# A change to a kernel

A Trainium2 kernel in Tile. Each change is traced through the code before it is run; then its result is given, and at the end why.

## The inputs

From the reference program:

~~~python
D_MODEL = 1024
BATCH = 1
SEQ = 256
DEPTH = 2
GRID_W = 64
CTX_LEN = 256
HEAD_DIM = 64
N_MIXERS = 4
GROUP_W = D_MODEL // N_MIXERS
MIX_W = N_MIXERS * GROUP_W
A_HEADS = GROUP_W // HEAD_DIM
A_KV_HEADS = A_HEADS // 2
WINDOW = 128
WIN_BLOCK = 128
B_HEADS = GROUP_W // HEAD_DIM
NB_ROWS = 8
NB_COLS = 16
NB_KEY_COLS = 2 * NB_COLS
CONV_W = 3
D_HEADS = GROUP_W // HEAD_DIM
SCAN_CHUNK = 64
LB_FLOOR = 1e-20
ROPE_THETA = 10000.0
AXIS_DIM = HEAD_DIM // 2
PEER_HEADS = 8
PEER_NKEYS = 128
PEER_EXPERTS = PEER_NKEYS * PEER_NKEYS
PEER_DQ = D_MODEL // 4
PEER_TOPK = 16
PEER_TOKEN_BLOCK = 128
N_MOD = 6
EPS = 1e-6
MASK_VALUE = -1e30
SPLIT_SIZES = (A_HEADS * HEAD_DIM, A_KV_HEADS * HEAD_DIM, A_KV_HEADS * HEAD_DIM,
               B_HEADS * HEAD_DIM, B_HEADS * HEAD_DIM, B_HEADS * HEAD_DIM,
               GROUP_W, GROUP_W, GROUP_W,
               GROUP_W, GROUP_W, GROUP_W, GROUP_W, GROUP_W)
IN_W = sum(SPLIT_SIZES)
_drawn_inputs = setup_inputs
def setup_inputs(seed: int = 0) -> dict:
    key = jax.random.key(seed)
    ks = jax.random.split(key, 21)
    nrm = lambda k, shape, s: jax.random.normal(k, shape, jnp.float32) * s
    return {
        'x': nrm(ks[0], (BATCH, SEQ, D_MODEL), 1.0),
        'c': nrm(ks[1], (BATCH, D_MODEL), 1.0),
        'ctx': nrm(ks[2], (BATCH, CTX_LEN, D_MODEL), 1.0),
        'c_ctx': nrm(ks[3], (D_MODEL,), 1.0),
        'w_mod': nrm(ks[4], (DEPTH, D_MODEL, N_MOD * D_MODEL), 0.5 * D_MODEL ** -0.5),
        'b_mod': nrm(ks[5], (DEPTH, N_MOD * D_MODEL), 0.02),
        'norm_mix': 1.0 + nrm(ks[6], (DEPTH, D_MODEL), 0.02),
        'norm_ffn': 1.0 + nrm(ks[7], (DEPTH, D_MODEL), 0.02),
        'w_in': nrm(ks[8], (DEPTH, D_MODEL, IN_W), D_MODEL ** -0.5),
        'conv_w': nrm(ks[9], (DEPTH, CONV_W, GROUP_W), CONV_W ** -0.5),
        'attn_sink': nrm(ks[10], (DEPTH, A_HEADS), 0.5),
        'na_rpb': nrm(ks[11], (DEPTH, B_HEADS, 2 * NB_ROWS - 1, 2 * NB_COLS - 1), 0.1),
        'lb_logits': nrm(ks[12], (DEPTH, GROUP_W), 0.5),
        'group_norm': 1.0 + nrm(ks[13], (DEPTH, MIX_W), 0.02),
        'w_out': nrm(ks[14], (DEPTH, MIX_W, D_MODEL), MIX_W ** -0.5),
        'peer_wq': nrm(ks[15], (DEPTH, D_MODEL, PEER_HEADS * PEER_DQ), D_MODEL ** -0.5),
        'peer_k1': nrm(ks[16], (DEPTH, PEER_NKEYS, PEER_DQ // 2), (PEER_DQ // 2) ** -0.5),
        'peer_k2': nrm(ks[17], (DEPTH, PEER_NKEYS, PEER_DQ // 2), (PEER_DQ // 2) ** -0.5),
        'peer_u': nrm(ks[18], (DEPTH, PEER_EXPERTS, D_MODEL), D_MODEL ** -0.5),
        'peer_v': nrm(ks[19], (DEPTH, PEER_EXPERTS, D_MODEL), PEER_HEADS ** -0.5),
        'final_norm': 1.0 + nrm(ks[20], (D_MODEL,), 0.02),
    }
def setup_inputs(seed=0):
    import zlib
    import numpy as np
    out = dict(_drawn_inputs(seed))
    spreads = {}
    factors = {'norm_mix': 4.002,
     'norm_ffn': 4.656,
     'attn_sink': 8.0,
     'na_rpb': 8.0,
     'group_norm': 4.936,
     'final_norm': 2.962}
    for name, (base, spread) in spreads.items():
        noise = np.random.default_rng([zlib.crc32(name.encode()), seed]).standard_normal(out[name].shape)
        drawn = base * np.exp(spread * noise) if base else spread * noise
        out[name] = jnp.asarray(drawn.astype(out[name].dtype))
    for name, factor in factors.items():
        out[name] = (out[name] * factor).astype(out[name].dtype)
    return out
~~~

## The kernel

This version passes the check below. Parts that the changes do not touch are left out, as marked.

~~~python
import math
from contextlib import ExitStack
import numpy as np
import concourse.bass as bass
import concourse.tile as tile
from concourse import mybir
F32 = mybir.dt.float32
F32R = mybir.dt.float32r
BF16 = mybir.dt.bfloat16
I32 = mybir.dt.int32
U32 = mybir.dt.uint32
U8 = mybir.dt.uint8
AF = mybir.ActivationFunctionType
ALU = mybir.AluOpType
AX = mybir.AxisListType
PSUM = bass.MemoryType.PSUM
DRAM = bass.MemoryType.DRAM
P = 128
D = 1024
KT = 8
C = 256
T = 512
DEPTH = 2
EPS = 1e-6
NEG = -1e30
LOG_FLOOR = math.log(1e-20)
NE = 128
NHEAD = 8
TOPK = 16
SIZES = (256, 128, 128, 256, 256, 256, 256, 256, 256, 256, 256, 256, 256, 256)
NAMES = ("aq", "ak", "av", "bq", "bk", "bv", "cx", "cb", "cc", "dq", "zf", "zb", "di", "dg")
SLABS = ("dq", "zf", "zb", "di", "aq", "akv", "bq", "bk", "bv", "cx", "cc", "cb", "dg")
LEVELS = (64, 32, 16, 8, 4, 2, 1)
REGIONS = ((0, 1, 16), (1, 2, 8), (2, 4, 5), (4, 8, 3), (8, 16, 1))
NCAND = sum((a1 - a0) * nb for a0, a1, nb in REGIONS)
NSP0 = 48
NSP1 = 48
def _columns():
    start = dict(zip(NAMES, np.cumsum((0,) + SIZES[:-1]).tolist()))
    cols = {n: np.arange(start[n], start[n] + s) for n, s in zip(NAMES, SIZES)}
    heads = cols["aq"].reshape(4, 64)
    cols["aq"] = heads[[0, 2, 1, 3]].reshape(-1)
    cols["akv"] = np.concatenate([cols["ak"], cols["av"]])
    return np.concatenate([cols[n] for n in SLABS])
def _constants():
# ... lines 46 to 75 left out
    out["iota"] = np.tile(np.arange(P, dtype=np.float32), (P, 1))
    return out
def _rpb_index():
    qc = np.arange(64)
    win0 = np.clip(qc - 8, 0, 48)
    kc = np.arange(64)
    ok = (kc[None, :] >= win0[:, None]) & (kc[None, :] < win0[:, None] + 16)
    dcol = np.clip(kc[None, :] - qc[:, None], -15, 15) + 15
    r = np.arange(4)
    drow = r[None, :] - r[:, None] + 7
    return drow, dcol, ok
# ... lines 87 to 115 left out
class Kernel:
    def __init__(self, tc, A, out, dbg=None):
        self.tc, self.nc, self.A, self.out = tc, tc.nc, A, out
        self.dbg = dbg or (lambda *a: None)
        self.n = 0
    def nm(self, s):
        self.n += 1
        return f"{s}_{self.n}"
    def t(self, pool, shape, dt=F32, tag=None, bufs=None):
        kw = {} if bufs is None else {"bufs": bufs}
        return pool.tile(shape, dt, tag=tag, name=self.nm(tag), **kw)
    def split(self, pool, src, shape, tag, bufs, low="gpsimd", high="scalar"):
        nc = self.nc
        h = self.t(pool, shape, F32R, tag + "H", bufs)
        lo = self.t(pool, shape, F32R, tag + "L", bufs)
        if high == "scalar":
            nc.scalar.activation(h, src, AF.Copy)
        else:
            nc.vector.tensor_copy(h, src)
        e = nc.gpsimd if low == "gpsimd" else nc.vector
        e.tensor_tensor(lo, src, h.bitcast(F32), op=ALU.subtract)
        return h, lo
    def mm3(self, ps, lhs, rhs, start=True, stop=True, skip=False):
        nc = self.nc
        n = len(lhs)
        seq = [(lhs[k][m], rhs[k][0]) for k in range(n) for m in range(2)] + [(lhs[k][0], rhs[k][1]) for k in range(n)]
        for m, (x, y) in enumerate(seq):
            nc.tensor.matmul(ps, x, y, start=start and m == 0, stop=stop and m == len(seq) - 1, skip_group_check=skip)
# ... lines 144 to 160 left out
    def consts_late(self, pool):
        nc, A = self.nc, self.A
        m = self.t(pool, [P, len(LEVELS) + 1, P], I32, tag="lm32", bufs=1)
        nc.sync.dma_start(m, A["lmask"])
        nc.vector.tensor_copy(self.lmask, m)
        for n in ("cmask", "cos", "sin", "amask", "iota"):
            nc.sync.dma_start(getattr(self, n), A[n])
        nc.vector.tensor_scalar(self.iota128, self.iota, 128.0, None, op0=ALU.mult)
    def silu_c(self, pool):
        nc = self.nc
        c = self.t(pool, [P, KT, 2], tag="cvec")
        nc.sync.dma_start(c, self.A["cT"])
        a = self.t(pool, [P, KT, 2], tag="cv1")
        l1 = self.t(pool, [P, KT, 2], tag="cv2")
        self.sc = self.t(pool, [P, KT, 2], tag="silu_c")
        self.sigmoid(a, l1, c)
        nc.vector.tensor_tensor(self.sc, c, a, op=ALU.mult)
    def sigmoid(self, out, tmp, z, tmp2=None):
        nc = self.nc
        nc.scalar.activation(tmp, z, AF.Abs)
        nc.scalar.activation(tmp, tmp, AF.Exp, scale=-1.0)
        nc.scalar.activation(tmp, tmp, AF.Ln, bias=self.one)
        nc.vector.scalar_tensor_tensor(out, z, 0.0, tmp, op0=ALU.min, op1=ALU.subtract)
        nc.scalar.activation(out, out, AF.Exp)
    def silu_rows(self, pool, pspool, tag):
        nc = self.nc
        rows = self.t(pool, [P, 2, D], tag="silu_rows", bufs=1)
        for v in range(2):
            for h in range(2):
                ps = self.t(pspool, [P, 4, P], tag=tag)
                for k in range(4):
                    nc.tensor.matmul(ps[:, k, :], self.sc[:, h * 4 + k, v:v + 1].to_broadcast([P, P]), self.ident,
                                     start=True, stop=True)
                nc.scalar.activation(rows[:, v, h * 512:h * 512 + 512], ps.rearrange("p k n -> p (k n)"), AF.Copy)
        return rows
    def mod_rows(self, l, m, d, modt, rows, pool, tag, bufs, streams=(0, 1)):
        nc = self.nc
        w = self.t(pool, [P, D], tag=tag, bufs=bufs)
        nc.sync.dma_start(w, self.A["w_modT"][l, m, d])
        for v in streams:
            j = self.t(pool, [P, D], BF16, tag="modj", bufs=1)
            nc.vector.tensor_tensor_reduce(j, w, rows[:, v, :], 1.0, self.bmod[l][:, m, d:d + 1],
                                           op0=ALU.mult, op1=ALU.add, accum_out=modt[:, m, d, v:v + 1])
    def mod_first(self, modt, pool, pspool):
# ... lines 205 to 218 left out
    def fold_norm(self, modt, m, norm, v=0):
        self.nc.vector.scalar_tensor_tensor(modt[:, m, :, v:], modt[:, m, :, v:], 1.0,
                                            norm.unsqueeze(2).to_broadcast([P, KT, 2 - v]), op0=ALU.add, op1=ALU.mult)
    def rstd_from(self, out, ps, n, eng=None):
        nc = self.nc
        nc.scalar.activation(out, ps, AF.Ln, scale=1.0 / n, bias=self.eps)
        nc.scalar.activation(out, out, AF.Exp, scale=-0.5)
    def norm_mod(self, lo, modt, msc, msh, hp, wp, psp, tag):
# ... lines 227 to 235 left out
        H = self.t(hp, [P, KT, T], F32R, tag=tag + "H", bufs=1)
        L = self.t(hp, [P, KT, T], F32R, tag=tag + "L", bufs=1)
# ... lines 238 to 247 left out
    def w_slab(self, pool, src):
        nc = self.nc
        w = self.t(pool, [P, KT, P], tag="wraw", bufs=3)
        nc.sync.dma_start(w, src)
        return self.split(pool, w, [P, KT, P], "w", 2)
    def proj(self, w, hx, lo, psp):
        ps = self.t(psp, [P, T], tag="mm")
        self.mm3(ps[:, lo:], [(w[0][:, k, :], w[1][:, k, :]) for k in range(KT)],
                 [(hx[0][:, k, lo:], hx[1][:, k, lo:]) for k in range(KT)])
        return ps
    def hgrn_lb(self, pool):
        nc = self.nc
        V = nc.vector
# ... lines 261 to 289 left out
    def gates(self, l, z, ct, k_out, G_out, rev, pool):
        nc = self.nc
        V, S = nc.vector, nc.scalar
# ... lines 293 to 317 left out
    def hgrn(self, l, q, k, G, di, pool, psp, opool):
# ... lines 319 to 364 left out
        for n, s in enumerate(LEVELS + (0,)):
            KB = self.t(pool, [P, 2, T], tag="big", bufs=6)
            QB = self.t(pool, [P, 2, T], tag="big", bufs=6)
            if s == 0:
                Gp.tensor_tensor(KB[:, :, lo:], k[0][:, :, lo:], k[1][:, :, lo:], op=ALU.add)
                Q = q
            else:
# ... lines 372 to 388 left out
                V.tensor_tensor(QB[:, :, lo:], QB[:, :, lo:], q[:, :, lo:], op=ALU.mult)
                Q = QB
            for t0 in range(lo // P, 4, 2):
                for hh in range(2):
                    pg = self.t(psp, [P, 2, 2, P], tag="sc")
                    r = slice(hh * 64, hh * 64 + 64)
                    for tt in range(2):
                        c = slice((t0 + tt) * P, (t0 + tt + 1) * P)
                        for ct in range(2):
                            nc.tensor.matmul(pg[:, tt, ct, :], KB[r, ct, c], Q[r, ct, c], start=True, stop=True)
                    dst = at[:, hh, t0:t0 + 2].rearrange("p a b t -> p (a b) t")
                    src = pg.rearrange("p a b t -> p (a b) t")
                    if n == 0:
                        S.activation(dst, src, AF.Copy)
                    else:
                        V.copy_predicated(dst, self.lmask[:, n].unsqueeze(1).to_broadcast([P, 4, P]), src)
        def o(tt, hh):
            po = self.t(psp, [P, 2, 64], tag="o")
            c = slice(tt * P, tt * P + P)
            r = slice(hh * 64, hh * 64 + 64)
            for ct in range(2):
                h = ct * 2 + hh
                terms = [(at[:, hh, tt, ct, :], di[:, tt, h * 64:h * 64 + 64])]
                for d in range(2):
                    if tt in states[d]:
                        terms.append((eG[d][r, ct, c], states[d][tt][r, ct, :]))
                for m, (x, y) in enumerate(terms):
                    nc.tensor.matmul(po[:, ct, :], x, y, start=m == 0, stop=m == len(terms) - 1)
            return po
        return o
    def attention(self, name, l, qT, kx, kc, v, heads, tt, y, pool, psp, mask=None, sink=None):
        nc = self.nc
        V, S = nc.vector, nc.scalar
        isctx = tt < 2
        n = C if isctx else T
        rm = self.t(pool, [P, 4], tag="rm", bufs=2)
        rs = self.t(pool, [P, 4], tag="rs", bufs=2)
        Pt = [self.t(pool, [P, 2, T], tag="big", bufs=6) for _ in range(2)]
        Pm = [Pt[h // 2][:, h % 2, :] for h in range(4)]
        src = []
        for h, (qi, ki, half, vc) in enumerate(heads):
            r = slice(half * 64, half * 64 + 64)
            ps = self.t(psp, [P, T], tag="sc")
            qa = qT[r, qi, tt * P:tt * P + P]
            if isctx:
                nc.tensor.matmul(ps[:, :C], qa, kc(ki)[r], start=True, stop=True)
                S.activation(Pm[h][:, :C], ps[:, :C], AF.Copy)
                V.tensor_reduce(rm[:, h:h + 1], ps[:, :C], axis=AX.X, op=ALU.max)
            else:
                nc.tensor.matmul(ps, qa, kx(ki)[r], start=True, stop=True)
                V.tensor_tensor_reduce(Pm[h], ps, mask(h), 1.0, -3.0e38, op0=ALU.add, op1=ALU.max,
                                       accum_out=rm[:, h:h + 1])
        if sink is not None:
            V.tensor_tensor(rm, rm, sink, op=ALU.max)
        nm = self.t(pool, [P, 4], tag="nm", bufs=2)
        V.tensor_scalar(nm, rm, -1.0, None, op0=ALU.mult)
        for h in range(4):
            S.activation(Pm[h][:, :n], Pm[h][:, :n], AF.Exp, bias=nm[:, h:h + 1], accum_out=rs[:, h:h + 1])
        if sink is not None:
            es = self.t(pool, [P, 4], tag="es", bufs=2)
            V.tensor_tensor(es, sink, rm, op=ALU.subtract)
            S.activation(es, es, AF.Exp)
            V.tensor_tensor(rs, rs, es, op=ALU.add)
        rz = self.t(pool, [P, 4], tag="rz", bufs=2)
        V.reciprocal(rz, rs)
        nk = n // P
        for h, (qi, ki, half, vc) in enumerate(heads):
            pt = self.t(psp, [P, 4, P], tag="tr")
            for c in range(nk):
                nc.tensor.transpose(pt[:, c, :], Pm[h][:, c * P:(c + 1) * P], self.ident)
            PT = self.t(pool, [P, 4, P], tag="PT", bufs=2)
            S.activation(PT[:, :nk], pt[:, :nk], AF.Copy)
            po = self.t(psp, [P, 64], tag="o")
            for c in range(nk):
                nc.tensor.matmul(po, PT[:, c, :], v[:, c, vc:vc + 64], start=c == 0, stop=c == nk - 1)
            V.tensor_scalar(y[:, tt, h * 64:h * 64 + 64], po, rz[:, h:h + 1], None, op0=ALU.mult)
    def group_out(self, l, g, y, tts, yT, pool, psp):
        nc = self.nc
        V, S = nc.vector, nc.scalar
        lo = tts[0]
        ss = self.t(pool, [P, 4], tag="ss", bufs=2)
        for tt in tts:
            j = self.t(pool, [P, 256], tag="junk", bufs=1)
            S.activation(j, y[:, tt, :], AF.Square, accum_out=ss[:, tt:tt + 1])
        rstd = self.t(pool, [P, 4], tag="rg", bufs=2)
        self.rstd_from(rstd[:, lo:], ss[:, lo:], 256)
        for tt in tts:
            V.tensor_scalar(y[:, tt, :], y[:, tt, :], rstd[:, tt:tt + 1], None, op0=ALU.mult)
        for ct in range(2):
            pt = self.t(psp, [P, T], tag="tr")
            for tt in tts:
                nc.tensor.transpose(pt[:, tt * P:(tt + 1) * P], y[:, tt, ct * P:(ct + 1) * P], self.ident)
            k = g * 2 + ct
            c = slice(lo * P, T)
            gn = self.gn[l][:, k:k + 1]
            S.activation(yT[0][:, k, c], pt[:, c], AF.Copy, scale=gn)
            V.scalar_tensor_tensor(yT[1][:, k, c], pt[:, c], gn, yT[0][:, k, c].bitcast(F32),
                                   op0=ALU.mult, op1=ALU.subtract)
    def mixers(self, l, modt, rest=None):
        nc, A, tc = self.nc, self.A, self.tc
        V, S, Gp = nc.vector, nc.scalar, nc.gpsimd
        last = l == DEPTH - 1
        lo = C if last else 0
        tts = list(range(lo // P, 4))
        with ExitStack() as es:
            hp = es.enter_context(tc.tile_pool(name=f"hp{l}", bufs=1))
            wp = es.enter_context(tc.tile_pool(name=f"wp{l}", bufs=2))
            fp = es.enter_context(tc.tile_pool(name=f"fp{l}", bufs=1))
            psp = es.enter_context(tc.tile_pool(name=f"ps{l}", bufs=2, space=PSUM))
            hx = self.norm_mod(0, modt, 1, 0, hp, fp, psp, "h")
            self.dbg(f"hH{l}", hx[0].bitcast(F32))
            self.dbg(f"hL{l}", hx[1].bitcast(F32))
            def feat(name, ct, lo):
                w = self.w_slab(wp, A["w_in"][l, SLABS.index(name) * 2 + ct])
                return self.proj(w, hx, lo, psp)
            def rows(name, dst, scale=1.0, lo=0):
                for ct in range(2):
                    ps = feat(name, ct, lo)
                    S.activation(dst[:, ct, lo:], ps[:, lo:], AF.Copy, scale=scale)
            def tokens(ps, lo, out):
                x = self.t(fp, [P, T], tag="t2", bufs=5)
                S.activation(x[:, lo:], ps[:, lo:], AF.Copy)
                pt = self.t(psp, [P, 4, P], tag="tr")
                for tt in range(lo // P, 4):
                    nc.tensor.transpose(pt[:, tt, :], x[:, tt * P:(tt + 1) * P], self.ident)
                if out is not None:
                    V.tensor_copy(out, pt)
                return pt
            q = self.t(fp, [P, 2, T], tag="dq")
            rows("dq", q, lo=lo)
            kd, Gd = [], []
            for d in range(2):
                kk = self.t(fp, [P, 2, T], tag=f"dk{d}")
                gg = self.t(fp, [P, 2, T], tag=f"dG{d}")
                for ct in range(2):
                    self.gates(l, feat(("zf", "zb")[d], ct, 0), ct, kk[:, ct, :], gg[:, ct, :], d == 1, fp)
                kd.append(kk)
                Gd.append(gg)
            di = self.t(fp, [P, 4, 256], tag="di")
            for ct in range(2):
                tokens(feat("di", ct, 0), 0, di[:, :, ct * P:(ct + 1) * P])
            self.dbg(f"dk0{l}", kd[0])
            self.dbg(f"dG0{l}", Gd[0])
            self.dbg(f"dG1{l}", Gd[1])
            of = self.hgrn(l, q, kd, Gd, di, fp, psp, fp)
            aq = self.t(fp, [P, 2, T], tag="aq")
            rows("aq", aq, 0.125, lo)
            ak = self.t(fp, [P, 1, T], tag="ak")
            S.activation(ak[:, 0, :], feat("akv", 0, 0), AF.Copy)
            av = self.t(fp, [P, 4, P], tag="av")
            tokens(feat("akv", 1, 0), 0, av)
            swap = [i ^ 16 for i in range(32)]
            for x in (aq[:, 0, C:], aq[:, 1, C:], ak[:, 0, C:]):
                sh = self.t(fp, [P, T], tag="t2", bufs=5)[:, :C]
                V.stream_shuffle(sh, x, mask=swap)
                Gp.tensor_tensor(sh, sh, self.sin, op=ALU.mult)
                V.tensor_tensor(x, x, self.cos, op=ALU.mult)
                V.tensor_tensor(x, x, sh, op=ALU.add)
            ya = self.t(fp, [P, 4, 256], tag="ya")
            ahead = [(0, 0, 0, 0), (1, 0, 0, 0), (0, 0, 1, 64), (1, 0, 1, 64)]
            for tt in tts:
                self.attention("a", l, aq, lambda ki: ak[:, ki, :], lambda ki: ak[:, ki, :C], av, ahead, tt, ya, fp, psp,
                               mask=lambda h: self.amask[:, tt - 2, :], sink=self.sink[l])
            u = self.t(fp, [P, 2, T], tag="big", bufs=6)
            yc = self.t(fp, [P, 2, T], tag="yc")
            rows("cx", u, lo=lo)
            for ct in range(2):
                ps = feat("cc", ct, lo)
                V.tensor_tensor(u[:, ct, lo:], u[:, ct, lo:], ps[:, lo:], op=ALU.mult)
                w = self.cw[l]
                V.tensor_scalar(yc[:, ct, lo:], u[:, ct, lo:], w[:, ct, 1:2], None, op0=ALU.mult)
                us = u[:, ct, lo:].rearrange("p (s t) -> p s t", t=C)
                ys = yc[:, ct, lo:].rearrange("p (s t) -> p s t", t=C)
                V.scalar_tensor_tensor(ys[:, :, 1:], us[:, :, :C - 1], w[:, ct, 0:1], ys[:, :, 1:],
                                       op0=ALU.mult, op1=ALU.add)
                V.scalar_tensor_tensor(ys[:, :, :C - 1], us[:, :, 1:], w[:, ct, 2:3], ys[:, :, :C - 1],
                                       op0=ALU.mult, op1=ALU.add)
            for ct in range(2):
                ps = feat("cb", ct, lo)
                V.tensor_tensor(yc[:, ct, lo:], yc[:, ct, lo:], ps[:, lo:], op=ALU.mult)
            yd = self.t(fp, [P, 4, 256], tag="yd")
            for ct in range(2):
                pt = tokens(feat("dg", ct, lo), lo, None)[:, lo // P:, :]
                sg = yd[:, lo // P:, ct * P:(ct + 1) * P]
                tmp = self.t(fp, [P, T], tag="t2", bufs=5)[:, :T - lo].rearrange("p (t c) -> p t c", c=P)
                self.sigmoid(sg, tmp, pt)
                V.tensor_tensor(sg, sg, pt, op=ALU.mult)
            for tt in tts:
                yv = yd[:, tt, :].rearrange("p (c h d) -> p h c d", c=2, h=2)
                for hh in range(2):
                    V.tensor_tensor(yv[:, hh], of(tt, hh), yv[:, hh], op=ALU.mult)
            if rest:
                rest(wp)
            bq = self.t(fp, [P, 2, T], tag="dk0")
            rows("bq", bq, 0.125, lo)
            bk = self.t(fp, [P, 2, T], tag="dk1")
            rows("bk", bk)
            bv = self.t(fp, [P, 4, 256], tag="dG0")
            for ct in range(2):
                tokens(feat("bv", ct, 0), 0, bv[:, :, ct * P:(ct + 1) * P])
            yb = self.t(fp, [P, 4, 256], tag="yb")
            bhead = [(0, 0, 0, 0), (0, 0, 1, 64), (1, 1, 0, 128), (1, 1, 1, 192)]
            for tt in tts:
                bias = []
                if tt >= 2:
                    for hh in range(2):
                        b = self.t(fp, [P, 2, T], tag="big", bufs=6)
                        Gp.memset(b[:, :, :C], 0.0)
                        nc.sync.dma_start(b[:, :, C:], A["bias"][l, tt - 2, :, hh * 2:hh * 2 + 2])
                        bias.append(b)
                self.attention("b", l, bq, lambda ki: bk[:, ki, :], lambda ki: bk[:, ki, :C], bv, bhead, tt, yb, fp, psp,
                               mask=lambda h: bias[h // 2][:, h % 2, :])
            yT = (self.t(hp, [P, KT, T], F32R, tag="hH"), self.t(hp, [P, KT, T], F32R, tag="hL"))
            self.dbg(f"ya{l}", ya)
            self.dbg(f"yb{l}", yb)
            self.dbg(f"yc{l}", yc)
            self.dbg(f"yd{l}", yd)
            self.group_out(l, 0, ya, tts, yT, fp, psp)
            self.group_out(l, 1, yb, tts, yT, fp, psp)
            ps = self.t(psp, [P, T], tag="mm")
            for ct in range(2):
                sq = self.t(fp, [P, T], tag="t2", bufs=5)
                S.activation(sq[:, lo:], yc[:, ct, lo:], AF.Square)
                nc.tensor.matmul(ps[:, lo:], self.ones, sq[:, lo:], start=ct == 0, stop=ct == 1)
            rstd = self.t(fp, [P, T], tag="t2", bufs=5)
            self.rstd_from(rstd[:, lo:], ps[:, lo:], 256)
            for ct in range(2):
                k = 4 + ct
                gn = self.gn[l][:, k:k + 1]
                V.tensor_tensor(yc[:, ct, lo:], yc[:, ct, lo:], rstd[:, lo:], op=ALU.mult)
                S.activation(yT[0][:, k, lo:], yc[:, ct, lo:], AF.Copy, scale=gn)
                V.scalar_tensor_tensor(yT[1][:, k, lo:], yc[:, ct, lo:], gn, yT[0][:, k, lo:].bitcast(F32),
                                       op0=ALU.mult, op1=ALU.subtract)
            self.group_out(l, 3, yd, tts, yT, fp, psp)
            self.dbg(f"yTH{l}", yT[0].bitcast(F32))
            self.dbg(f"yTL{l}", yT[1].bitcast(F32))
            for d in range(KT):
                ps = self.proj(self.w_slab(wp, A["w_out"][l, d]), yT, lo, psp)
                for s in range(lo // C, 2):
                    c = slice(s * C, s * C + C)
                    V.scalar_tensor_tensor(self.xT[:, d, c], ps[:, c], modt[:, 2, d, s:s + 1], self.xT[:, d, c],
                                           op0=ALU.mult, op1=ALU.add)
    def topk_rows(self, sc, tt, hs, v16, i16, pool):
        V = self.nc.vector
        s = sc[:, tt, :]
        s2 = self.t(pool, [P, P], tag="tk2", bufs=2)
        v, i = v16[:, tt, hs, :], i16[:, tt, hs, :]
        V.max(v[:, 0:8], s)
        V.max_index(i[:, 0:8], v[:, 0:8], s)
        V.match_replace(s2, v[:, 0:8], s, -3.0e38)
        V.max(v[:, 8:16], s2)
        V.max_index(i[:, 8:16], v[:, 8:16], s2)
    def select(self, tt, v16, i16f, pool, psp):
        nc = self.nc
        V, S, Gp = nc.vector, nc.scalar, nc.gpsimd
        cs = self.t(pool, [P, NHEAD, NCAND], tag="cs", bufs=2)
        ci = self.t(pool, [P, NHEAD, NCAND], tag="ci", bufs=2)
        vv = v16[:, tt].rearrange("p (h x) k -> p h x k", x=2)
        ii = i16f[:, tt].rearrange("p (h x) k -> p h x k", x=2)
        off = 0
        for a0, a1, nb in REGIONS:
            na = a1 - a0
            shape = [P, NHEAD, na, nb]
            for e, o, s in ((V, cs, vv), (Gp, ci, ii)):
                e.tensor_tensor(o[:, :, off:off + na * nb].rearrange("p h (a b) -> p h a b", b=nb),
                                s[:, :, 0, a0:a1].unsqueeze(3).to_broadcast(shape),
                                s[:, :, 1, 0:nb].unsqueeze(2).to_broadcast(shape), op=ALU.add)
            off += na * nb
        ts = self.t(pool, [P, NHEAD, TOPK], tag="ts", bufs=2)
        pos = self.t(pool, [P, NHEAD, TOPK], U32, tag="pos", bufs=2)
        for h in range(NHEAD):
            s2 = self.t(pool, [P, NCAND], tag="cs2", bufs=2)
            V.max(ts[:, h, 0:8], cs[:, h, :])
            V.max_index(pos[:, h, 0:8], ts[:, h, 0:8], cs[:, h, :])
            V.match_replace(s2, ts[:, h, 0:8], cs[:, h, :], -3.0e38)
            V.max(ts[:, h, 8:16], s2)
            V.max_index(pos[:, h, 8:16], ts[:, h, 8:16], s2)
        pf = self.t(pool, [P, NHEAD, TOPK], tag="pf", bufs=2)
        V.tensor_copy(pf, pos)
        eid = self.t(pool, [P, NHEAD, TOPK], tag="eid", bufs=2)
        for h in range(NHEAD):
            for k in range(TOPK):
                j = self.t(pool, [P, NCAND], tag="lkj", bufs=2)
                V.scalar_tensor_tensor(j, self.iota[:, :NCAND], pf[:, h, k:k + 1], ci[:, h, :],
                                       op0=ALU.is_equal, op1=ALU.mult, accum_out=eid[:, h, k:k + 1])
        ei = self.t(pool, [P, NHEAD, TOPK], I32, tag="ei", bufs=2)
        V.tensor_copy(ei, eid)
        V.tensor_scalar(ei, ei, 127, None, op0=ALU.bitwise_and)
        jf = self.t(pool, [P, NHEAD, TOPK], tag="jf", bufs=2)
        V.tensor_copy(jf, ei)
        V.tensor_tensor(eid, eid, jf, op=ALU.subtract)
        te = self.t(pool, [P, NHEAD, TOPK], tag="te", bufs=2)
        V.tensor_tensor(te, ts, ts[:, :, 0:1].to_broadcast([P, NHEAD, TOPK]), op=ALU.subtract)
        S.activation(ts, te, AF.Exp)
        sm = self.t(pool, [P, NHEAD], tag="gsum", bufs=2)
        V.tensor_reduce(sm, ts, axis=AX.X, op=ALU.add)
        V.reciprocal(sm, sm)
        V.tensor_tensor(ts, ts, sm.unsqueeze(2).to_broadcast([P, NHEAD, TOPK]), op=ALU.mult)
        pt = self.t(psp, [P, 4, P], tag="G")
        for n, x in enumerate((jf, eid, ts)):
            nc.tensor.transpose(pt[:, n, :], x.rearrange("p h k -> p (h k)"), self.ident)
        sl = self.t(pool, [P, 3, P], tag="slots", bufs=2)
        S.activation(sl, pt[:, :3], AF.Copy)
        return sl
    def peer(self, l, modt, side=None):
        nc, A, tc = self.nc, self.A, self.tc
        V, S, Gp = nc.vector, nc.scalar, nc.gpsimd
        last = l == DEPTH - 1
        lo = C if last else 0
        n = T - lo
        tts = list(range(lo // P, 4))
        nsp = NSP1 if last else NSP0
        with ExitStack() as es:
            cp = es.enter_context(tc.tile_pool(name=f"pc{l}", bufs=1))
            dp = es.enter_context(tc.tile_pool(name=f"pd{l}", bufs=1, space=DRAM))
            psp = es.enter_context(tc.tile_pool(name=f"pp{l}", bufs=2, space=PSUM))
            Gd = self.t(dp, [P, 8, NE, 64], tag="gd")
            sp_d = self.t(dp, [NE, P, T], tag="spd")
            loads = {}
            def u_pair(i):
                ga = self.t(cp, [P, 2, T], tag="ga", bufs=3)
                for e in range(2):
                    w = self.t(cp, [P, KT, P], tag="uraw", bufs=3)
                    nc.sync.dma_start(w, A["uT"][l, i + e])
                    wh, wl = self.split(cp, w, [P, KT, P], "u", 2)
                    ps = self.t(psp, [P, T], tag="S")
                    self.mm3(ps[:, lo:], [(wh[:, k, :], wl[:, k, :]) for k in range(KT)],
                             [(h2[0][:, k, lo:], h2[1][:, k, lo:]) for k in range(KT)])
                    S.activation(ga[:, e, lo:], ps[:, lo:], AF.Gelu_apprx_tanh)
                return ga
            with ExitStack() as e1:
                sp = e1.enter_context(tc.tile_pool(name=f"psm{l}", bufs=1))
                v16 = self.t(sp, [P, 4, 16, 16], tag="v16")
                i16 = self.t(sp, [P, 4, 16, 16], U32, tag="i16")
                i16f = self.t(sp, [P, 4, 16, 16], tag="i16f")
                with tc.tile_pool(name=f"pq{l}", bufs=2) as qp:
                    h2 = self.norm_mod(lo, modt, 4, 3, cp, qp, _Alias(psp, mm="S"), "p")
                    self.dbg(f"h2H{l}", h2[0].bitcast(F32))
                    k12 = self.t(qp, [P, 2, P], tag="k12", bufs=1)
                    nc.sync.dma_start(k12, A["k12"][l])
                    for hq in range(NHEAD):
                        for half in range(2):
                            ws = self.w_slab(qp, A["w_q"][l, hq * 2 + half])
                            ps = self.proj(ws, h2, lo, _Alias(psp, mm="S"))
                            qT = self.t(qp, [P, T], tag="qT", bufs=2)
                            S.activation(qT[:, lo:], ps[:, lo:], AF.Copy)
                            pq = self.t(psp, [P, 4, P], tag="G")
                            for tt in tts:
                                nc.tensor.matmul(pq[:, tt, :], qT[:, tt * P:(tt + 1) * P], k12[:, half, :],
                                                 start=True, stop=True)
                            sc = self.t(qp, [P, 4, P], tag="sck", bufs=2)
                            S.activation(sc[:, tts[0]:], pq[:, tts[0]:], AF.Copy)
                            for tt in tts:
                                self.topk_rows(sc, tt, hq * 2 + half, v16, i16, sp)
                    V.tensor_copy(i16f[:, tts[0]:], i16[:, tts[0]:])
                    iv = i16f[:, tts[0]:].rearrange("p t (h x) k -> p (t h) x k", x=2)[:, :, 0, :]
                    V.tensor_scalar(iv, iv, 128.0, None, op0=ALU.mult)
                with tc.tile_pool(name=f"pg{l}", bufs=1) as gp:
                    for tt in tts:
                        sl = self.select(tt, v16, i16f, sp, psp)
                        self.dbg(f"slots{l}_{tt}", sl)
                        for b in range(2):
                            st = self.t(gp, [P, NE, 64], tag="gst", bufs=2)
                            for t0 in range(0, 64, 4):
                                pg = self.t(psp, [P, 4, P], tag="G")
                                for t in range(4):
                                    x = b * 64 + t0 + t
                                    Y = self.t(sp, [P, P], tag="Y", bufs=4)
                                    V.tensor_scalar(Y, self.iota, sl[:, 0, x:x + 1], sl[:, 2, x:x + 1],
                                                    op0=ALU.is_equal, op1=ALU.mult)
                                    X = self.t(sp, [P, P], tag="X", bufs=4)
                                    V.tensor_scalar(X, self.iota128, sl[:, 1, x:x + 1], None, op0=ALU.is_equal)
                                    nc.tensor.matmul(pg[:, t, :], Y, X, start=True, stop=True)
                                S.activation(st[:, :, t0:t0 + 4], pg.rearrange("p t i -> p i t"), AF.Copy)
                            nc.sync.dma_start(Gd[:, tt * 2 + b], st)
                    for i in range(0, nsp, 2):
                        ga = u_pair(i)
                        nc.sync.dma_start(sp_d[i:i + 2, :, lo:].rearrange("i j t -> j i t"), ga[:, :, lo:])
            with ExitStack() as e2:
                vp = e2.enter_context(tc.tile_pool(name=f"pv{l}", bufs=2))
                acc = self.t(cp if last else vp, [P, KT, T], tag="acc", bufs=1) if not last else None
                if last:
                    pacc = [self.t(psp, [P, 2, C], tag=f"pa{b}", bufs=1) for b in range(4)]
                order = list(range(nsp, NE, 2)) + list(range(0, nsp, 2))
                def fetch(i):
                    if i >= nsp:
                        return u_pair(i)
                    ga = self.t(cp, [P, 2, T], tag="ga", bufs=3)
                    nc.sync.dma_start(ga[:, :, lo:], sp_d[i:i + 2, :, lo:].rearrange("i j t -> j i t"))
                    return ga
                nxt = fetch(order[0])
                for g, i in enumerate(order):
                    ga = nxt
                    if g + 1 < len(order):
                        nxt = fetch(order[g + 1])
                    nb = n // 64
                    gt = self.t(vp, [P, 8, 2, 64], tag="gt")
                    nc.sync.dma_start(gt[:, :nb], Gd[:, lo // 64:, i:i + 2, :])
                    V.tensor_tensor(ga[:, :, lo:].rearrange("p e (b t) -> p e b t", t=64),
                                    ga[:, :, lo:].rearrange("p e (b t) -> p e b t", t=64),
                                    gt[:, :nb].rearrange("p b e t -> p e b t"), op=ALU.mult)
                    ah = self.t(vp, [P, 2, T], F32R, tag="ah")
                    al = self.t(vp, [P, 2, T], F32R, tag="al")
                    S.activation(ah[:, :, lo:], ga[:, :, lo:], AF.Copy)
                    V.tensor_tensor(al[:, :, lo:], ga[:, :, lo:], ah[:, :, lo:].bitcast(F32), op=ALU.subtract)
                    w = self.t(vp, [P, 2, D], tag="vraw")
                    nc.sync.dma_start(w, A["v"][l, i:i + 2].rearrange("i j d -> j i d"))
                    vh, vl = self.split(vp, w, [P, 2, D], "v", 2, low="vector")
                    for d in range(KT):
                        dc = slice(d * P, d * P + P)
                        lhs = [(vh[:, e, dc], vl[:, e, dc]) for e in range(2)]
                        rhs = [(ah[:, e, lo:], al[:, e, lo:]) for e in range(2)]
                        if last:
                            self.mm3(pacc[d // 2][:, d % 2, :], lhs, rhs, start=g == 0 and d % 2 == 0,
                                     stop=g == len(order) - 1, skip=True)
                        else:
                            ps = self.t(psp, [P, T], tag="V", bufs=4)
                            self.mm3(ps, lhs, rhs)
                            if g == 0:
                                V.tensor_copy(acc[:, d, :], ps)
                            else:
                                V.tensor_tensor(acc[:, d, :], acc[:, d, :], ps, op=ALU.add)
                    if side:
                        side(g, vp, psp)
                for d in range(KT):
                    for s in range(lo // C, 2):
                        c = slice(s * C, s * C + C)
                        src = pacc[d // 2][:, d % 2, :] if last else acc[:, d, c]
                        V.scalar_tensor_tensor(self.xT[:, d, c], src, modt[:, 5, d, s:s + 1], self.xT[:, d, c],
                                               op0=ALU.mult, op1=ALU.add)
    def run(self, stop=None):
        nc, A, tc = self.nc, self.A, self.tc
        V, S = nc.vector, nc.scalar
        with ExitStack() as es:
            cp = es.enter_context(tc.tile_pool(name="cp", bufs=1))
            S.preload_act_table_set("natural_log_exp_and_others")
            self.consts(cp)
            self.xT = self.t(cp, [P, KT, T], tag="xT")
            self.silu_c(cp)
            self.bmod, self.nmix, self.nffn, self.gn, self.cw, self.sink = [], [], [], [], [], []
            for l in range(DEPTH):
                for lst, name, shape in ((self.bmod, "b_mod", [P, 6, KT]), (self.nmix, "norm_mix", [P, KT]),
                                         (self.nffn, "norm_ffn", [P, KT]), (self.gn, "group_norm", [P, KT]),
                                         (self.cw, "conv_w", [P, 2, 3])):
                    t = self.t(cp, shape, tag=f"{name}{l}")
                    nc.gpsimd.dma_start(t, A[name][l])
                    lst.append(t)
                t = self.t(cp, [P, 4], tag=f"sink{l}")
                nc.gpsimd.dma_start(t, A["sink"][l:l + 1, :].to_broadcast([P, 4]))
                self.sink.append(t)
            fin = self.t(cp, [P, KT], tag="fin")
            nc.gpsimd.dma_start(fin, A["final_norm"])
            mods = [self.t(cp, [P, 6, KT, 2], tag=f"mod{l}") for l in range(DEPTH)]
            with tc.tile_pool(name="sr", bufs=1) as srp:
                with tc.tile_pool(name="wm", bufs=1) as wm, tc.tile_pool(name="wmp", bufs=2, space=PSUM) as wmp:
                    nc.sync.dma_start(self.xT, A["xT"])
                    rows = self.silu_rows(srp, wmp, "mm")
                    self.mod_first(mods[0], wm, wmp)
                    for d in range(KT):
                        self.mod_rows(0, 1, d, mods[0], rows, wm, "wmod", 4)
                    self.fold_norm(mods[0], 1, self.nmix[0])
                    self.consts_late(wm)
                self.hgrn_lb(cp)
                def rest(pool):
                    for m in (2, 3, 4, 5):
                        for d in range(KT):
                            self.mod_rows(0, m, d, mods[0], rows, pool, "wraw", 3)
                    self.fold_norm(mods[0], 4, self.nffn[0])
                self.mixers(0, mods[0], rest)
            self.dbg("mod0", mods[0])
            self.dbg("xT1_0", self.xT)
            if stop == "mix0":
                return
            todo = [(m, d) for m in range(6) for d in range(KT)]
            def side(g, vp, psp):
                if g == 0:
                    self.rows1 = self.silu_rows(vp, psp, "G")
                elif todo:
                    m, d = todo.pop(0)
                    self.mod_rows(1, m, d, mods[1], self.rows1, vp, "wmod1", 2, (0, 1) if m < 2 else (1,))
                    if not todo:
                        self.fold_norm(mods[1], 1, self.nmix[1])
                        self.fold_norm(mods[1], 4, self.nffn[1], 1)
            self.peer(0, mods[0], side)
            self.dbg("mod1", mods[1])
            self.dbg("xT2_0", self.xT)
            if stop == "peer0":
                return
            self.mixers(1, mods[1])
            self.dbg("xT1_1", self.xT)
            self.peer(1, mods[1])
            self.dbg("xT2_1", self.xT)
            with tc.tile_pool(name="fn", bufs=2) as fp, tc.tile_pool(name="fnp", bufs=1, space=PSUM) as fpp:
                ps = self.t(fpp, [P, C], tag="fps")
                for k in range(KT):
                    sq = self.t(fp, [P, C], tag="sq")
                    S.activation(sq, self.xT[:, k, C:], AF.Square)
                    nc.tensor.matmul(ps, self.ones, sq, start=k == 0, stop=k == KT - 1)
                rstd = self.t(fp, [P, C], tag="rstd", bufs=1)
                self.rstd_from(rstd, ps, D)
                o = self.t(fp, [P, KT, C], tag="o", bufs=1)
                for k in range(KT):
                    V.scalar_tensor_tensor(o[:, k, :], self.xT[:, k, C:], fin[:, k:k + 1], rstd,
                                           op0=ALU.mult, op1=ALU.mult)
                nc.sync.dma_start(self.out, o)
class _Alias:
    def __init__(self, pool, **names):
        self.pool, self.names = pool, names
    def tile(self, shape, dt, tag=None, **kw):
        return self.pool.tile(shape, dt, tag=self.names.get(tag, tag), **kw)
def kernel(**inputs):
    import concourse.bacc as _bacc
    from concourse.bass_utils import run_bass_kernel_spmd as _run
    inp = {k: np.asarray(v) for k, v in inputs.items()}
    arrays = _layout(inp)
    nc = _bacc.Bacc("TRN2", target_bir_lowering=False, num_devices=1)
    A = {}
    feeds = {}
    for name, a in arrays.items():
        feeds[f"in_{name}_dram"] = a
        A[name] = nc.dram_tensor(f"in_{name}_dram", a.shape, mybir.dt.from_np(a.dtype), kind="ExternalInput").ap()
    out = nc.dram_tensor("out_0_dram", (P, KT, C), F32, kind="ExternalOutput").ap()
    with tile.TileContext(nc) as tc:
        Kernel(tc, A, out).run()
    r = _run(nc, [feeds], core_ids=[0])
    o = r.results[0]["out_0_dram"]
    return np.ascontiguousarray(o.transpose(2, 1, 0).reshape(1, C, D))
~~~

## The check

Each version is built for the chip and then run in the instruction-level simulator with its race detector on. The run must end, and the outputs must be finite and agree with the reference within bounds. A version can fail by a data race, a semaphore race, a deadlock, NaN or inf, wrong values, a read of memory that it has not written, or a refusal by the build. The simulator fills memory that was never written with NaN and refuses most reads of bytes that still belong to an earlier tile. Tile gives a tile its slot at its first write; tiles of one tag take their slots in the order in which the code first writes them, while other ready work may be reordered; a deadlock over slots is found when the kernel is built.

## Change 1, to the kernel above

~~~diff
--- before.py
+++ after.py
@@ -586,7 +586,7 @@
             bv = self.t(fp, [P, 4, 256], tag="dG0")
             for ct in range(2):
                 tokens(feat("bv", ct, 0), 0, bv[:, :, ct * P:(ct + 1) * P])
-            yb = self.t(fp, [P, 4, 256], tag="yb")
+            yb = self.t(fp, [P, 4, 256], tag="dq")
             bhead = [(0, 0, 0, 0), (0, 0, 1, 64), (1, 1, 0, 128), (1, 1, 1, 192)]
             for tt in tts:
                 bias = []
@@ -852,7 +852,7 @@
                 def rest(pool):
                     for m in (2, 3, 4, 5):
                         for d in range(KT):
-                            self.mod_rows(0, m, d, mods[0], rows, pool, "wraw", 3)
+                            self.mod_rows(0, m, d, mods[0], rows, pool, "wmod", 1)
                     self.fold_norm(mods[0], 4, self.nffn[0])
                 self.mixers(0, mods[0], rest)
             self.dbg("mod0", mods[0])
~~~

### Trace

1. The diff, line by line.
 - Hunk 1: in `mixers`, `yb` of shape `[P, 4, 256]` leaves tag "yb" of pool `fp` and takes tag "dq", the tag of `q = self.t(fp, [P, 2, T], tag="dq")`.
 - Hunk 2: in `rest`, `mod_rows` moves its `w` (`[P, D]`, F32) from tag "wraw" with 3 slots to "wmod" with 1 slot, in the pool passed by `rest(wp)`.

2. Hunk 1, size. `q` holds 2 x 512 x 4 = 4096 bytes per partition; `yb` holds 4 x 256 x 4 = 4096. `fp` is opened with `bufs=1`, and neither call gives `bufs`, so "dq" is one slot of 4096 bytes. Sharing between these two shapes cannot enlarge it.

3. Does anything read `q` after `yb` is first written? `q` is written by `rows("dq", q, lo=lo)`. Its printed readers are `V.tensor_tensor(QB[:, :, lo:], QB[:, :, lo:], q[:, :, lo:], op=ALU.mult)` for the seven non-zero levels and `Q = q` for s = 0, read by `nc.tensor.matmul(pg[:, tt, ct, :], KB[r, ct, c], Q[r, ct, c], ...)`. All belong to the `hgrn` call. Lines 319 to 364 are left out, so `eG` and `states` are not printed in the making. The closure `o` names `at`, `di`, `states` and `eG`; its calls `of(tt, hh)` stand in the `yd` loop, ahead of `rest(wp)` and of the `yb` line. Whatever those names hold, their last read precedes `yb` in the code.

4. `yb`'s first write is `V.tensor_scalar(y[:, tt, h * 64:h * 64 + 64], po, rz[:, h:h + 1], ...)` inside `self.attention("b", ...)`. The slot is given there, once every accessor of `q` is done. Could that wait form a circle? It would need a reader of `q` to depend on attention "b". The readers need `KB`, `QB` and `pg`, all served from tiles written earlier: "big" tiles are first written in code order, those of `hgrn` before the `bias` and `Pt` tiles. No reader of `q` looks forward, so the wait is one-way.

5. Is all of `yb` that gets read also written? Layer 0 has `tts` = 0..3: four heads x 64 columns fill 256 columns of each of the four rows. Layer 1 has `lo` = 256 and `tts` = 2, 3, so rows 0 and 1 stay with `q`'s old slot contents. `group_out(l, 1, yb, tts, ...)` reads `y[:, tt, :]` and `y[:, tt, ct * P:(ct + 1) * P]` only for `tt in tts`, so rows 2 and 3. `self.dbg` is a lambda doing nothing in this run. No unwritten row is touched.

6. Hunk 2, the loop. Layer 0 only: `self.mixers(1, mods[1])` passes no `rest`. There are 4 x 8 = 32 trips.
 - Trip 1 (m=2, d=0): `nc.sync.dma_start(w, ...)` fills the slot; two `tensor_tensor_reduce` calls, v = 0 and 1, read it and write `modt[:, 2, 0, v:v + 1]`.
 - Trip 2 (m=2, d=1): its DMA must await both of those reads.
 - Trip 17 (m=4, d=0): the same pattern.
 - Trip 32 (m=5, d=7): the last, then `fold_norm(mods[0], 4, ...)`.

7. Can one slot hang? DMA d+1 awaits reductions d; reductions d await DMA d and the single `modj` slot, written and left on VectorE. Each trip holds only one `w`, and its readers follow immediately, so no trip needs a second slot before freeing the first. The later `w_slab` loads keep "wraw" with its three slots, released by `split`, and do not depend on "wmod". The cost is exposed DMA latency: the Trainium skill puts a roughly fixed 2 µs on every transfer.

8. Is the data overwritten early? The slot passes on only after both reductions release it, by tracked dependencies. `rows` comes from `srp`, still open around `self.mixers(0, mods[0], rest)`. The DMA shape `[P, D]` and source are unchanged, and "wmod" with 4 slots lives in the separate pool `wm`, already closed.

9. Space. Layer 0: `fp` loses 4096 bytes ("yb"), `wp` gains 1 x 4096 ("wmod"), net 0 bytes. Layer 1: `fp` loses 4096 and `wp` gains nothing. "wraw" keeps 3 slots through `w_slab`. The total does not exceed the earlier one.

10. Weighing. No fault emerges from the printed lines. The riskiest access is `yb`'s write into `q`'s slot; it is closed by `q`'s readers all lying in the `hgrn` call that precedes attention "b", with equal 4096-byte sizes. The single "wmod" slot only serialises. The forecast is a pass, somewhat slower in `rest`.

Verdict before the run: it passes the check (chance of passing: 95 in 100).

### Result

The version passed the check.

## Why change 1 passed

A near version was refused by the build:

~~~text
ValueError: Not enough space for pool "fp0" with 108.4375 kb per partition, max_allocated=0 in MemoryType.SB. There was 100.6875 kb per partition left
  Pool allocated at kernel.py:496
  line 912, in kernel: Kernel(tc, A, out).run()
  line 822, in run: with ExitStack() as es:
~~~

From that version to this one:

~~~diff
--- before.py
+++ after.py
@@ -587,5 +587,5 @@
             for ct in range(2):
                 tokens(feat("bv", ct, 0), 0, bv[:, :, ct * P:(ct + 1) * P])
-            yb = self.t(fp, [P, 4, 256], tag="yb")
+            yb = self.t(fp, [P, 4, 256], tag="dq")
             bhead = [(0, 0, 0, 0), (0, 0, 1, 64), (1, 1, 0, 128), (1, 1, 1, 192)]
             for tt in tts:
@@ -853,5 +853,5 @@
                     for m in (2, 3, 4, 5):
                         for d in range(KT):
-                            self.mod_rows(0, m, d, mods[0], rows, pool, "wmod", 2)
+                            self.mod_rows(0, m, d, mods[0], rows, pool, "wmod", 1)
                     self.fold_norm(mods[0], 4, self.nffn[0])
                 self.mixers(0, mods[0], rest)
~~~

The place most likely to break was space in `mixers` layer 0. `wp` is opened before `fp`, so each slot added to `wp` reduces what `fp0` finds left. The new tag "wmod" adds a slot of 1024 x 4 = 4096 bytes to `wp`, because "wraw" keeps its three slots for `w_slab`.

The near version had two such slots and kept `yb` under its own tag. The message gives 108.4375 kb wanted and 100.6875 left, 7.75 short. Moving `yb` to "dq" takes 4 from `fp0` (104.4375), and `"wmod", 1` returns 4 (104.6875). The pool then fits with 0.25 to spare. Either line alone would leave it 3.75 short. The rule comes from the message and from the shapes in the code.

The reuse is sound on the printed lines: `q` and `yb` are both 4096 bytes, the printed reads of `q` lie in `hgrn`, and `yb` is first written later, in attention "b". Layer 1 leaves rows 0 and 1 of `yb` unwritten, but `group_out` reads only `for tt in tts`. One "wmod" slot cannot lock, since each trip's two reductions release it before the next load.

On a chip. No chip run of this version is shown, and a pass in the simulator leaves that open.

The trace in hindsight. The forecast was right. Step 9 decided it: `fp` minus 4096 bytes and `wp` plus 4096 bytes give net 0 in layer 0, and the message's figures agree, since the spare stays at 0.25 kb. The trace could not see how thin that spare is. Step 3 covers only printed readers of `q`; the left-out lines of `hgrn` stay unseen, though the pass shows no conflict in the simulator. The result settles the doubts about a slot deadlock in steps 4 and 7 and about unwritten rows in step 5. The slower `rest` of step 10 was not run for time.

To carry over. When a tile moves to a new tag in a pool opened before a large one, add the new slots to the earlier pool and check that the later pool still fits in what is left. When a tag with one slot is shared, also check that the old tile's last reader comes before the new tile's first write.
